# A change to a kernel

A Trainium2 kernel in raw Bass. Each change is traced through the code before it is run; then its result is given, and at the end why.

## The inputs

From the reference program:

~~~python
D_MODEL = 1024
BATCH = 1
SEQ = 1024
DEPTH = 1
N_META = 16
HEAD_DIM = 64
ATTN_HEADS = 8
ATTN_WIDTH = ATTN_HEADS * HEAD_DIM
CONV_WIDTH = D_MODEL - ATTN_WIDTH
CONV_GROUPS = CONV_WIDTH // HEAD_DIM
CONV_K = 3
BLOCK_Q = 128
N_EXPERT_GROUPS = 4
EXPERTS_PER_GROUP = 8
N_EXPERTS = N_EXPERT_GROUPS * EXPERTS_PER_GROUP
TOP_K = 2
D_EXPERT = 512
EXPERT_BLOCK = 128
EPS = 1e-6
MASK_VALUE = -1e30
SPLIT_SIZES = (ATTN_WIDTH, ATTN_WIDTH, ATTN_WIDTH, ATTN_HEADS, CONV_WIDTH, CONV_WIDTH, CONV_WIDTH)
PROJ_COLS = sum(SPLIT_SIZES)
SPLIT_POINTS = tuple(int(p) for p in np.cumsum(SPLIT_SIZES)[:-1])
kernel_name = "hymba_fox_shortconv_hiermoe_block"
_drawn_inputs = setup_inputs
def setup_inputs(seed: int = 0) -> dict:
    key = jax.random.key(seed)
    ks = jax.random.split(key, 20)
    def nrm(k, shape, scale):
        return jax.random.normal(k, shape, jnp.float32) * scale
    return {
        "x": nrm(ks[0], (BATCH, SEQ, D_MODEL), 1.0),
        "meta_tokens": nrm(ks[1], (N_META, D_MODEL), 1.0),
        "norm_mix_g": 1.0 + nrm(ks[2], (DEPTH, D_MODEL), 0.02),
        "w_in": nrm(ks[3], (DEPTH, D_MODEL, PROJ_COLS), D_MODEL ** -0.5),
        "b_forget": jax.random.uniform(ks[4], (DEPTH, ATTN_HEADS), jnp.float32, 1.0, 5.0),
        "q_norm_g": 1.0 + nrm(ks[5], (DEPTH, HEAD_DIM), 0.02),
        "k_norm_g": 1.0 + nrm(ks[6], (DEPTH, HEAD_DIM), 0.02),
        "conv_w": nrm(ks[7], (DEPTH, CONV_K, CONV_WIDTH), CONV_K ** -0.5),
        "attn_out_g": 1.0 + nrm(ks[8], (DEPTH, ATTN_WIDTH), 0.02),
        "conv_out_g": 1.0 + nrm(ks[9], (DEPTH, CONV_WIDTH), 0.02),
        "w_out": nrm(ks[10], (DEPTH, D_MODEL, D_MODEL), D_MODEL ** -0.5),
        "norm_ffn_g": 1.0 + nrm(ks[11], (DEPTH, D_MODEL), 0.02),
        "w_router_group": nrm(ks[12], (DEPTH, D_MODEL, N_EXPERT_GROUPS), D_MODEL ** -0.5),
        "b_router_group": nrm(ks[13], (DEPTH, N_EXPERT_GROUPS), 0.01),
        "w_router_expert": nrm(ks[14], (DEPTH, D_MODEL, N_EXPERTS), D_MODEL ** -0.5),
        "b_router_expert": nrm(ks[15], (DEPTH, N_EXPERTS), 0.01),
        "w_gate": nrm(ks[16], (DEPTH, N_EXPERTS, D_MODEL, D_EXPERT), D_MODEL ** -0.5),
        "w_up": nrm(ks[17], (DEPTH, N_EXPERTS, D_MODEL, D_EXPERT), D_MODEL ** -0.5),
        "w_down": nrm(ks[18], (DEPTH, N_EXPERTS, D_EXPERT, D_MODEL), D_EXPERT ** -0.5),
    }
def setup_inputs(seed=0):
    import zlib
    import numpy as np
    out = dict(_drawn_inputs(seed))
    spreads = {}
    factors = {'q_norm_g': 3.452,
     'k_norm_g': 3.147,
     'attn_out_g': 3.227,
     'conv_out_g': 3.105,
     'norm_ffn_g': 2.898,
     'b_router_group': 6.689,
     'b_router_expert': 5.342}
    for name, (base, spread) in spreads.items():
        noise = np.random.default_rng([zlib.crc32(name.encode()), seed]).standard_normal(out[name].shape)
        drawn = base * np.exp(spread * noise) if base else spread * noise
        out[name] = __import__('jax').numpy.asarray(drawn.astype(out[name].dtype))
    for name, factor in factors.items():
        out[name] = (out[name] * factor).astype(out[name].dtype)
    return out
~~~

## The kernel

This version passes the check below. Parts that the changes do not touch are left out, as marked.

~~~python
import concourse.bass as bass
from concourse import mybir
from contextlib import ExitStack
F32 = mybir.dt.float32
# ... lines 5 to 10 stand in the diff
P = 128
D = 1024
KT = D // P
T = 1024
NT = T // P
META = 16
KEYS = T + META
KPAD = KEYS + META
H = 8
HD = 64
AW = H * HD
CW = D - AW
CT = CW // P
AUG = HD + 2
NG = 4
NE = 32
EG = NE // NG
F = 512
FT = F // P
EPS = 1e-6
NEG = -1e30
MAX_OVER = 2 * T // P - 1
COLS = NE + MAX_OVER + 3
# ... lines 34 to 38 left out
BASE = 16512
class Plan:
    def __init__(self, nc, at, end):
        self.nc, self.at, self.end = nc, at, end
    def __call__(self, name, shape, dt=F32):
        n = 1
        for s in shape[1:]:
            n *= s
        size = n * (2 if dt == BF16 else 4)
        t = self.nc.alloc_sbuf_tensor_at(name, list(shape), dt, offset=self.at)
        self.at += -(-size // 32) * 32
        assert self.at <= self.end, (name, self.at, self.end)
        return t
# ... lines 52 to 84 left out
def groups(i):
    blocks = list(range(i + 2))
# ... lines 87 to 96 left out
def build(nc, x, meta, g_mix, w_in, b_forget, gq, gk, conv_w, g_attn, g_conv, w_out, g_ffn,
          w_rg, b_rg, w_re, b_re, w_gate, w_up, w_down, out):
    ctx = ExitStack()
    with ctx:
        def sem(name):
            return ctx.enter_context(nc.semaphore(name))
        top = BASE + 212800
        small = Plan(nc, BASE, BASE + 20000)
        ident = small("ident", [P, P])
# ... lines 106 to 118 left out
        gconvT = small("gconvT", [P, CT])
        convwT = small("convwT", [P, 3, CT])
        bf_b = small("bf_b", [P, H])
        gqk_b = small("gqk_b", [P, 2, HD])
        br_c = small("br_c", [NG + NE, 1])
        stat = small("stat", [P, 2, H])
        ms = small("ms", [P, 4])
        negmax = small("negmax", [P, 2])
        rowsum = small("rowsum", [P, 2, H])
        lT = small("lT", [P, T])
        logits = small("logits", [P, NT, NG + NE])
        tokcode = small("tokcode", [P, NT])
        gates = small("gates", [P, 2, NT])
        eps_b = small("eps_b", [P, 1])
        one_b = small("one_b", [P, 1])
        gtab = small("gtab", [P, COLS], I32)
        stab = small("stab", [P, COLS], I32)
        bexp = small("bexp", [P, COLS], I32)
        nblocks = small("nblocks", [P, 1], I32)
        idxg = small("idxg", [P, 2], I32)
        idxs = small("idxs", [P, 2], I32)
        A0 = small.at
        p = Plan(nc, A0, top)
        uT = p("uT", [P, KT, KEYS])
        ring_at = p.at
        win = p("win", [P, 3, KT, AW + H])
        conv = p("conv", [P, CT, T])
        v_at = p.at
        v = p("v", [P, NT + 1, AW])
        qT_at = p.at
        qT = p("qT", [P, H, T])
        kT = p("kT", [P, H, KPAD])
        kn_at = p.at
        c_ = Plan(nc, qT_at, kn_at)
        xin = c_("xin", [P, 2, D])
        hn = c_("hn", [P, 2, D])
        sqj = c_("sqj", [P, D])
# ... lines 156 to 193 left out
        oc = Plan(nc, ring_at, v_at)
        rowhot = oc("rowhot", [P, 2 * NT, P])
        colhot = oc("colhot", [P, 2 * NT, COLS])
        over = oc("over", [P, 2, NE])
        nover = oc("nover", [P, NE])
        cnt = oc("cnt", [P, NE])
        bcmp = oc("bcmp", [P, MAX_OVER + 3, NE])
        r8 = [oc(f"r8_{n}", [P, 2, NT]) for n in range(10)]
        r4 = [oc(f"r4_{n}", [P, NT, NG]) for n in range(2)]
        tabf = [oc(f"tabf_{n}", [P, COLS]) for n in range(3)]
        iotag = oc("iotag", [P, NG])
        w_ = Plan(nc, v_at, top)
# ... lines 206 to 224 stand in the diff
        ONE_BANK = NH - H - 1
        def pt_bank(n, no):
            return 6 if no % 2 == 0 or n >= ONE_BANK else 2
        big = ps[:, :, :].rearrange("p b n -> p (b n)")
        def buf(job, width, rows=P):
            at = 3 * 512 * side(job)
            return big[0:rows, at:at + width]
        dram_u2 = nc.dram_tensor("u2_rows", [T, D], F32).ap()
        dram_h1 = nc.dram_tensor("h1_rows", [T, D], F32).ap()
        ys = nc.dram_tensor("expert_rows", [2 * T, D], F32).ap()
# ... lines 235 to 270 left out
        rows_out = sem("u2_rows_out")
        h1_out = sem("h1_rows_out")
        gexp_ready = sem("gexp_ready")
        route_ready = sem("route_ready")
        gate_ask = sem("gate_ask")
        gate_exp = sem("gate_exp")
# ... lines 277 to 303 stand in the diff
            eng.wait_ge(used[side(job)], uses(job))
        toks = [NT] + list(range(NT))
        def rows(t):
# ... lines 307 to 312 stand in the diff
        def width(i):
            return KPAD if i == NT - 1 else META + P * (i + 1)
        def banks(i):
            return -(-width(i) // 512)
# ... lines 317 to 323 left out
        def _(sp):
            w_in_k = w_in.rearrange("(k p) c -> p k c", p=P)
            def load_x(n):
                t = toks[n]
                if n >= 2:
                    sp.wait_ge(hn_ready, n - 1)
                src = meta[:, :] if t == NT else x[P * t:P * (t + 1), :]
                sp.dma_start(xin[0:rows(t), n % 2, :], src).then_inc(x_in[n % 2], 16)
            def load_chunk(u):
                s = u % 3
                if u >= 3:
                    wait_made(sp, ("B", u - 3))
# ... lines 336 to 339 left out
                else:
                    col = (COL_V, AW, 0)[u - CT]
                    n = AW + H if col == COL_V else AW
                    sp.dma_start(win[:, s, :, 0:n], w_in_k[:, :, col:col + n]).then_inc(win_in[s], 16)
# ... lines 344 to 355 left out
            wait_made(sp, ("Q", NT - 1))
            sp.dma_start(wo[:, :, :], w_out.rearrange("(k p) c -> p k c", p=P)).then_inc(wo_in, 16)
            sp.dma_start(gffn_b[:, :], g_ffn.partition_broadcast(P)).then_inc(wo_in, 16)
            for i in range(NT):
                if i:
                    wait_used(sp, ("W", i - 1))
                sp.dma_start(xr[:, :], x[P * i:P * (i + 1), :]).then_inc(xr_in, 16)
            sp.wait_ge(pv_done, NH)
            def load_expert(e, s):
                sp.dma_start(wg[:, s, :, :], w_gate[e].rearrange("(k p) f -> p k f", p=P)).then_inc(wg_in[s], 16)
                sp.dma_start(wu[:, s, :, :], w_up[e].rearrange("(k p) f -> p k f", p=P)).then_inc(wu_in[s], 16)
                sp.dma_start(wd[:, s, :, :], w_down[e].rearrange("(k p) f -> p k f", p=P)).then_inc(wd_in[s], 16)
            load_expert(0, 0)
# ... lines 369 to 395 stand in the diff
            def then(ins):
                count[0] += 1
                ins.then_inc(pool_step, 1)
                pool.wait_ge(pool_step, count[0])
            for tile_, value in ((ident, 0.0), (identb, 0.0), (maskb, 0.0), (tri, 1.0), (tris, 1.0),
                                 (ones, 1.0), (sel, 0.0), (eps_b, EPS), (one_b, 1.0), (blockones, 0.0), (lf, 0.0), (fz, 0.0), (kn, 1.0), (qn, 1.0)):
                then(nc.gpsimd.memset(tile_[:], value))
            for tile_, op, fill in ((ident, ALU.not_equal, 1.0), (identb, ALU.not_equal, 1.0)):
# ... lines 404 to 434 left out
            pool.wait_ge(conv_done, CT)
            nc.gpsimd.memset(kT[:, :, KEYS:], 0.0).then_inc(consts, 1)
            for i in range(NT):
                wait_used(pool, ("W", i))
# ... lines 439 to 449 stand in the diff
                pool.wait_ge(idx_ready, s + 1)
                nc.gpsimd.indirect_dma_start(
                    out=xg[:, s, :], out_offset=None, in_=dram_u2[:, :],
# ... lines 453 to 484 stand in the diff
        def _(pe):
            mm = nc.tensor.matmul
            def start(job):
                if uses(job) > 1:
                    pe.wait_ge(used[side(job)], uses(job) - 1)
            def done(job, last):
                last.then_inc(made[side(job)], 1)
            def turn_x(t, n):
# ... lines 493 to 496 left out
                for k in range(KT):
                    last = nc.tensor.transpose(buf(job, KT * P)[:, P * k:P * k + r],
                                               hn[0:r, n % 2, P * k:P * (k + 1)], ident[0:r, 0:r])
# ... lines 500 to 503 left out
            def channels(kind, c):
# ... lines 505 to 507 left out
                n_chunk, size, at = (2, 512, META) if kind == "B" else (3, (T + 2) // 3, META - 2)
                for j in range(n_chunk):
                    for k in range(KT):
                        last = mm(ps[:, 3 * side(job) + j, 0:size], win[:, c % 3, k, P * sect:P * (sect + 1)],
                                  uT[:, k, at + size * j:at + size * (j + 1)], start=(k == 0), stop=(k == KT - 1))
                done(job, last)
            def conv_mean(c):
# ... lines 515 to 517 left out
                for j in range(2):
                    last = mm(ps[:, 3 * side(job) + j, :], blockones[:, :], ysq[:, 512 * j:512 * (j + 1)],
                              start=True, stop=True)
                done(job, last)
            def tokens(job, slot, n_chunk, size):
# ... lines 523 to 525 left out
                for j in range(n_chunk):
                    for k in range(KT):
                        last = mm(ps[0:rows(t), 3 * side(job) + j, 0:size], uT[:, k, a:b],
                                  win[:, slot, k, size * j:size * (j + 1)], start=(k == 0), stop=(k == KT - 1))
                done(job, last)
            def turn_heads(job, n):
# ... lines 532 to 534 left out
                src, at = (kn, toks.index(t)) if kind == "KT" else (qn, t)
                r = rows(t)
                for h in range(H):
                    last = nc.tensor.transpose(buf(job, H * P)[0:AUG, P * h:P * h + r], src[0:r, at % 2, h, :],
                                               ident[0:r, 0:r])
                done(job, last)
            def scores(n):
# ... lines 542 to 546 left out
                size = width(i) // banks(i)
# ... lines 548 to 550 left out
                at = META + P * i - size * b
                done(job, mm(ps[:, b0 + b, at:size], identb[:, :], maskb[:, 0:size - at], start=False, stop=True))
            def turn(n, g):
# ... lines 554 to 560 left out
                for m, j in enumerate(groups(heads[n][0])[g]):
                    at = max(0, META + P * (j - 1))
                    last = nc.tensor.transpose(ps[:, pt_bank(n, no), P * m:P * (m + 1)],
                                               probs[:, n % 2, at:at + P], ident[:, :])
                last.then_inc(pt_made, 1)
            def times_v(n, part, parts):
# ... lines 567 to 570 left out
                blocks = [(g, j) for g, js in enumerate(gs) for j in js]
                for g, j in blocks[len(blocks) * part // parts:len(blocks) * (part + 1) // parts]:
# ... lines 573 to 577 left out
                    last = mm(ps[a:a + HD, OB, P * (h // 2):P * (h // 2 + 1)], v[0:r, t, HD * h:HD * (h + 1)],
                              pT[0:r, n % 2, P * j:P * (j + 1)], start=(j == 0), stop=(j == i + 1))
                    if j == i + 1:
                        last.then_inc(pv_done, 1)
            def extra(kind, i):
# ... lines 583 to 585 left out
                if kind == "N":
                    pe.wait_ge(l2_ready, i + 1)
                    last = nc.tensor.transpose(ps[0:H, b0, 0:P], l2[:, :], ident[:, :])
                elif kind == "M":
# ... lines 590 to 592 left out
                    for c in range(CT):
                        last = mm(ps[:, b0, P * c:P * (c + 1)], sel[:, c, :], l2T[:, :], start=False,
                                  stop=(c == CT - 1))
                elif kind == "W":
# ... lines 597 to 600 left out
                    for j in range(2):
                        for k in range(KT):
                            lhs = aT[:, k, :] if k < CT else conv[:, k - CT, P * i:P * (i + 1)]
                            last = mm(ps[:, b0 + j, :], lhs, wo[:, k, 512 * j:512 * (j + 1)],
                                      start=(k == 0), stop=(k == KT - 1))
                elif kind == "U":
                    pe.wait_ge(u2_ready, i + 1)
                    for k in range(KT):
                        last = nc.tensor.transpose(buf(job, D)[:, P * k:P * (k + 1)], u2[:, P * k:P * (k + 1)],
                                                   ident[:, :])
                else:
                    wait_used(pe, ("U", i))
                    for k in range(KT):
                        last = mm(ps[0:NG + NE, b0, 0:P], wr[:, k, :], u2T[:, k, :], start=(k == 0),
# ... lines 615 to 652 left out
            wait_used(pe, ("KT", NT - 1))
# ... lines 654 to 677 left out
            for t in range(NT):
                last = nc.tensor.transpose(ps[:, 3 * side(job), (NG + NE) * t:(NG + NE) * (t + 1)],
                                           lT[0:NG + NE, P * t:P * (t + 1)], ident[0:NG + NE, 0:NG + NE])
            done(job, last)
# ... lines 682 to 685 left out
            mm(ps[:, b0, 0:NT * NE], tris[:, :], both[:, :, :].rearrange("p t e -> p (t e)"), start=True, stop=False)
            mm(ps[:, b0, 0:NT * NE], ones[:, :], prev[:, 0:NT, :].rearrange("p t e -> p (t e)"),
               start=False, stop=True)
            done(job, mm(ps[:, b0, NT * NE:(NT + 1) * NE], ones[:, :], prev[:, NT, :], start=True, stop=True))
            job = ("TABLE", 0)
            start(job)
            pe.wait_ge(gate_ask, 3)
            for m in range(2 * NT):
                last = mm(ps[:, 3 * side(job), 0:COLS], rowhot[:, m, :], colhot[:, m, :],
# ... lines 695 to 731 stand in the diff
            A = nc.scalar.activation
            def then(ins):
                count[0] += 1
                ins.then_inc(act_step, 1)
                act.wait_ge(act_step, count[0])
            def inv_root(dst, src, scale):
                then(A(dst, src, ACT.Ln, bias=eps_b[0:dst.shape[0], :], scale=scale))
                return A(dst, dst, ACT.Exp, scale=-0.5)
            nc.scalar.preload_act_table_set("natural_log_exp_and_others")
            act.wait_ge(consts, 1)
            for n, t in enumerate(toks):
# ... lines 743 to 747 left out
                inv_root(ms[0:r, n % 2:n % 2 + 1], ms[0:r, n % 2:n % 2 + 1], 1.0 / D).then_inc(rs_ready, 1)
            def conv_root(c):
# ... lines 750 to 753 left out
                A(rsb[:, :], buf(("R", c), T), ACT.Ln, bias=eps_b[:, :]).then_inc(used[side(("R", c))], 1)
                wait_used(act, ("R", c))
                count[0] -= 1
                A(rsb[:, :], rsb[:, :], ACT.Exp, scale=-0.5).then_inc(rsb_ready, 1)
            for c in range(CT):
# ... lines 759 to 763 left out
                A(csb[:, :].rearrange("p (j n) -> p j n", j=3), ps[:, b0:b0 + 3, 0:(T + 2) // 3],
                  ACT.Copy).then_inc(used[side(job)], 1)
# ... lines 766 to 769 left out
                A(ysq[:, :], conv[:, c, :], ACT.Square).then_inc(ysq_ready, 1)
            for n, t in enumerate(toks):
# ... lines 772 to 776 left out
                A(fz[0:r, t, :], ps[0:r, b0 + 1, AW - VC:VC], ACT.Copy).then_inc(used[side(job)], 1)
# ... lines 778 to 781 left out
            A(fe[:, :, :], fe[:, :, :], ACT.Ln, bias=one_b[:, :]).then_inc(fe_ready, 1)
            n = 0
            for job in JOBS:
                kind, t = job[0], job[1]
                if kind in ("K", "Q"):
# ... lines 787 to 790 left out
                    A(sq[0:r, :], ps[0:r, 3 * side(job), :], ACT.Square).then_inc(sq_ready, 1)
# ... lines 792 to 794 left out
                elif kind in ("KT", "QT"):
# ... lines 796 to 799 left out
                    dst = kT[0:AUG, :, slice(*u_cols(t))] if kind == "KT" else qT[0:AUG, :, P * t:P * (t + 1)]
                    A(dst, buf(job, H * P)[0:AUG, :].rearrange("p (h n) -> p h n", h=H)[:, :, 0:r],
                      ACT.Copy).then_inc(used[side(job)], 1)
            def evict(n):
                for g, js in enumerate(groups(heads[n][0])):
                    no = group_no(n, g)
                    if no % 2:
# ... lines 807 to 809 left out
                        A(pT[:, n % 2, P * js[0]:P * (js[-1] + 1)], ps[:, pt_bank(n, no), 0:P * len(js)],
                          ACT.Copy).then_inc(pt_out[1], 1)
            def extra(kind, i):
                if kind == "ASQ":
# ... lines 814 to 816 left out
                    A(asq[:, :], ot[:, :], ACT.Square).then_inc(asq_ready, 1)
                elif kind == "ARS":
# ... lines 819 to 822 left out
                    A(rsa[:, :], ps[:, 3 * side(job), :], ACT.Ln).then_inc(used[side(job)], 1)
                    wait_used(act, job)
                    A(rsa[:, :], rsa[:, :], ACT.Exp, scale=-0.5).then_inc(rsa_ready, 1)
                elif kind == "URS":
                    wait_used(act, ("W", i))
                    then(A(u2sq[:, :], h1b[:, :], ACT.Square, accum_out=ms[:, 2:3]))
                    inv_root(ms[:, 2:3], ms[:, 2:3], 1.0 / D).then_inc(u2rs_ready, 1)
                else:
# ... lines 831 to 834 left out
                    A(u2T[:, :, :].rearrange("p k n -> p (k n)"), buf(job, D), ACT.Copy).then_inc(used[side(job)], 1)
            extras = {1: "ASQ", 3: "ARS", 5: "URS", 6: "U"}
            for n, (i, h) in enumerate(heads):
# ... lines 838 to 840 left out
                if n >= 2:
                    last = len(groups(heads[n - 2][0])) - 1
                    act.wait_ge(pt_made, group_no(n - 2, last) + 1)
                job = ("S", i, h)
                A(probs[:, n % 2, 0:width(i)].rearrange("p (b n) -> p b n", b=banks(i)),
# ... lines 846 to 849 left out
            evict(NH - 1)
            for kind in ("ASQ", "ARS", "URS", "U"):
                extra(kind, NT - 1)
            act.wait_ge(gate_ask, 1)
# ... lines 854 to 877 stand in the diff
            V = nc.vector
            def then(ins):
                count[0] += 1
                ins.then_inc(dve_step, 1)
                dve.wait_ge(dve_step, count[0])
# ... lines 883 to 887 left out
            def take_turned(t):
# ... lines 889 to 891 left out
                V.tensor_tensor(uT[:, :, a:b], buf(job, KT * P).rearrange("p (k n) -> p k n", k=KT)[:, :, 0:r],
                                bc(gmixT[:, :], [P, KT, r]), ALU.mult).then_inc(used[side(job)], 1)
            for n, t in enumerate(toks):
# ... lines 895 to 898 left out
                V.tensor_scalar(hn[0:r, n % 2, :], xin[0:r, n % 2, :], ms[0:r, n % 2:n % 2 + 1], None,
                                ALU.mult).then_inc(hn_ready, 1)
# ... lines 901 to 905 left out
            def conv_norm(c):
                dve.wait_ge(rsb_ready, c + 1)
                V.scalar_tensor_tensor(conv[:, c, :], conv[:, c, :], gconvT[:, c:c + 1], rsb[:, :],
                                       ALU.mult, ALU.mult).then_inc(conv_done, 1)
            for c in range(CT):
# ... lines 911 to 914 left out
                V.tensor_tensor(uc[:, :].rearrange("p (j n) -> p j n", j=3), ps[:, b0:b0 + 3, 0:(T + 2) // 3],
                                csb[:, :].rearrange("p (j n) -> p j n", j=3), ALU.mult).then_inc(used[side(job)], 1)
# ... lines 917 to 923 left out
                V.tensor_tensor(y, y, buf(job, T), ALU.mult).then_inc(used[side(job)], 1)
# ... lines 925 to 931 left out
            V.scalar_tensor_tensor(fe[:, :, :], fz[:, :, :], -1.0, fz[:, :, :], ALU.mult, ALU.max).then_inc(f_ready, 1)
# ... lines 933 to 951 left out
            for kind, t in [j for j in JOBS if j[0] in ("K", "Q")]:
# ... lines 953 to 956 left out
                V.tensor_reduce(stat[0:r, n % 2, :], sq[0:r, :].rearrange("p (h d) -> p h d", h=H), AX.X,
                                ALU.add).then_inc(ss_ready, 1)
                at = toks.index(t) if kind == "K" else t
                dst = (kn if kind == "K" else qn)[0:r, at % 2, :, :]
                if at >= 2:
                    wait_made(dve, ("KT", toks[at - 2]) if kind == "K" else ("QT", at - 2))
# ... lines 963 to 967 left out
                src = ps[0:r, 3 * side(job), :].rearrange("p (h d) -> p h d", h=H)
                V.tensor_tensor(dst[:, :, 0:HD], src, bc(stat[0:r, n % 2, :], [r, H, HD]),
                                ALU.mult).then_inc(used[side(job)], 1)
                wait_used(dve, job)
                if kind == "Q":
                    V.tensor_tensor(dst[:, :, 0:HD], dst[:, :, 0:HD],
                                    gqk_b[:, 0, :].unsqueeze(1).broadcast_to([P, H, HD]),
                                    ALU.mult).then_inc(kn_ready, 1)
                else:
                    dve.sem_inc(kn_ready, 1)
                n += 1
            def extra(kind, i):
                if kind == "O":
# ... lines 981 to 984 left out
                    V.tensor_tensor(l2[:, :], rowsum[:, i % 2, :], rowsum[:, i % 2, :],
                                    ALU.mult).then_inc(l2_ready, 1)
# ... lines 987 to 990 left out
                elif kind == "M":
# ... lines 992 to 994 left out
                    V.tensor_tensor(aT[:, :, :].rearrange("p k n -> p (k n)"), ot[:, :], rsa[:, :],
                                    ALU.mult).then_inc(aT_ready, 1)
                elif kind == "W":
# ... lines 998 to 1002 left out
                    V.tensor_tensor(h1b[:, :], buf(job, D), xr[:, :], ALU.add).then_inc(used[side(job)], 1)
                elif kind == "U2":
                    dve.wait_ge(u2rs_ready, i + 1)
                    if i:
                        dve.wait_ge(rows_out, 16 * i)
                        wait_made(dve, ("U", i - 1))
                    V.scalar_tensor_tensor(u2[:, :], h1b[:, :], ms[:, 2:3], gffn_b[:, :], ALU.mult,
                                           ALU.mult).then_inc(u2_ready, 1)
                else:
                    job = ("L", i)
                    wait_made(dve, job)
                    V.tensor_scalar(lT[0:NG + NE, P * i:P * (i + 1)], ps[0:NG + NE, 3 * side(job), 0:P],
                                    br_c[:, :], None, ALU.add).then_inc(used[side(job)], 1)
# ... lines 1016 to 1075 left out
            V.tensor_tensor(r4[0][:, :, :], gl, bc(gmax, [P, NT, NG]), ALU.subtract).then_inc(gate_ask, 1)
# ... lines 1077 to 1103 left out
            then(V.tensor_reduce(nover[:, :], c7, AX.X, ALU.add))
            then(V.tensor_copy(over[:, 0, :], nover[:, :]))
            cur = 0
            for d in (1, 2, 4, 8, 16):
                then(V.tensor_copy(over[:, 1 - cur, 0:d], over[:, cur, 0:d]))
                then(V.tensor_tensor(over[:, 1 - cur, d:], over[:, cur, d:], over[:, cur, 0:NE - d], ALU.add))
                cur = 1 - cur
            end = over[:, cur, :]
            begin = over[:, 1 - cur, :]
            NX = COLS - NE
            then(V.tensor_tensor(bcmp[:, 0:NX, :], end.unsqueeze(1).broadcast_to([P, NX, NE]),
                                 bc(iota128[:, 0:NX], [P, NX, NE]), ALU.is_le))
# ... lines 1116 to 1122 stand in the diff
                then(V.tensor_reduce(ovs[:, k, :], et[:, :, :], AX.X, ALU.add))
            lim1 = lim.unsqueeze(1).broadcast_to([P, 16, 7])
            c16 = t256[:, :, 8:15]
            flat = r8[4][:, :, :].rearrange("p k t -> p (k t)")
            then(V.tensor_tensor(c16, bc(flat, [P, 16, 7]), lim1, ALU.is_ge))
            then(V.tensor_reduce(r8[5][:, :, :].rearrange("p k t -> p (k t)"), c16, AX.X, ALU.add))
            then(V.scalar_tensor_tensor(row, jblk, -float(P), rank, ALU.mult, ALU.add))
            then(V.tensor_scalar(gt0, jblk, 0.0, None, ALU.is_gt))
            then(V.scalar_tensor_tensor(col, jblk, float(NE - 1), ovs, ALU.add, ALU.add))
            then(V.tensor_tensor(col, col, r8[3][:, :, :], ALU.subtract))
            then(V.tensor_tensor(col, col, gt0, ALU.mult))
            then(V.tensor_tensor(col, col, r8[3][:, :, :], ALU.add))
# ... lines 1135 to 1137 left out
            for k in range(2):
                for t in range(NT):
                    m = NT * k + t
                    V.tensor_scalar(rowhot[:, m, :], iota128[:, :], row[:, k, t:t + 1], None, ALU.is_equal)
                    ins = V.tensor_scalar(colhot[:, m, :], iota128[:, 0:COLS], col[:, k, t:t + 1],
                                          code[:, k, t:t + 1], ALU.is_equal, ALU.mult)
# ... lines 1144 to 1147 left out
            V.tensor_copy(c, buf(job, COLS)).then_inc(used[side(job)], 1)
            wait_used(dve, job)
            then(V.tensor_scalar(pad, c, 0.5, float(NOWHERE), ALU.is_lt, ALU.mult))
            then(V.scalar_tensor_tensor(pad, c, -1.0, pad, ALU.add, ALU.add))
            V.tensor_copy(stab[:, :], pad)
# ... lines 1153 to 1176 stand in the diff
          "b_router_expert", "w_gate", "w_up", "w_down"]
def kernel(**inputs):
    import numpy as _np
    import concourse.bacc as _bacc
    from concourse import mybir as _mybir
# ... lines 1182 to 1194 left out
~~~

## The check

Each version is built for the chip and then run in the instruction-level simulator with its race detector on. The run must end, and the outputs must be finite and agree with the reference within bounds. A version can fail by a data race, a semaphore race, a deadlock, NaN or inf, wrong values, a read of memory that it has not written, or a refusal by the build. The simulator fills memory that was never written with NaN and refuses most reads of bytes that still belong to an earlier tile.

## Change 1, to the kernel above

~~~diff
--- before.py
+++ after.py
@@ -5,6 +5,7 @@
 BF16 = mybir.dt.bfloat16
 I32 = mybir.dt.int32
 U32 = mybir.dt.uint32
+F32R = mybir.dt.float32r
 ALU = mybir.AluOpType
 ACT = mybir.ActivationFunctionType
 AX = mybir.AxisListType
@@ -206,19 +207,23 @@
         wg = w_("wg", [P, 2, KT, F])
         wu = w_("wu", [P, 2, KT, F])
         wd = w_("wd", [P, 2, FT, D])
-        e_ = Plan(nc, oc.at, v_at)
+        raw = {"g": wg, "u": wu, "d": wd}
+        f_ = Plan(nc, A0, v_at - 4 * (2 * 2 * D))
+        sil = f_("sil", [P, F])
+        hid = f_("hid", [P, F])
+        xh = f_("xh", [P, KT, P], F32R)
+        xl = f_("xl", [P, KT, P], F32R)
+        hh = f_("hh", [P, FT, P], F32R)
+        hl = f_("hl", [P, FT, P], F32R)
+        wh = f_("wh", [P, 2, KT, F], F32R)
+        wl = f_("wl", [P, 2, KT, F], F32R)
+        e_ = Plan(nc, v_at - 4 * (2 * 2 * D), v_at)
         xg = e_("xg", [P, 2, D])
         yb = e_("yb", [P, 2, D])
-        f_ = Plan(nc, A0, ring_at)
-        xT = f_("xT", [P, KT, P])
-        sil = f_("sil", [P, F])
-        hid = f_("hid", [P, F])
-        hidT = f_("hidT", [P, FT, P])
-        g_ = Plan(nc, f_.at, ring_at)
-        h1t = g_("h1t", [P, 2, D])
         l_ = Plan(nc, v_at, top)
-        y0 = l_("y0", [P, 2, D])
-        y1 = l_("y1", [P, 2, D])
+        h1t = l_("h1t", [P, NT, D])
+        y0 = l_("y0", [P, NT, D])
+        y1 = l_("y1", [P, NT, D])
         ps = ctx.enter_context(nc.psum_tensor("ps", [P, 8, 512], F32))
         OB = 7
         NH = H * NT
@@ -277,27 +282,27 @@
         wg_in = [sem("wg_in_0"), sem("wg_in_1")]
         wu_in = [sem("wu_in_0"), sem("wu_in_1")]
         wd_in = [sem("wd_in_0"), sem("wd_in_1")]
-        g_done = sem("g_done")
-        u_done = sem("u_done")
-        y_done = [sem("y_done_0"), sem("y_done_1")]
         xg_in = [sem("xg_in_0"), sem("xg_in_1")]
         x_turned = sem("x_turned")
-        xT_dve = sem("xT_dve")
-        xT_act = sem("xT_act")
+        xh_ready = sem("xh_ready")
+        xl_ready = sem("xl_ready")
+        w_high = {m: sem(f"high_parts_{m}") for m in "gud"}
+        w_low = {m: sem(f"low_parts_{m}") for m in "gud"}
+        w_used = sem("halves_used")
         sil_ready = sem("sil_ready")
         hid_ready = sem("hid_ready")
         hid_turned = sem("hid_turned")
-        hidT_ready = sem("hidT_ready")
-        yb_dve = sem("yb_dve")
-        yb_act = sem("yb_act")
+        hh_ready = sem("hh_ready")
+        hl_ready = sem("hl_ready")
+        y_taken = sem("y_taken")
         ys_out = [sem("ys_out_0"), sem("ys_out_1")]
         idx_ready = sem("idx_ready")
         pool_pass = sem("pool_pass")
         yb_free = sem("yb_free")
         all_out = sem("all_expert_rows_out")
-        y_in = [sem("y_in_0"), sem("y_in_1")]
+        y_in = sem("y_in")
         fin_ready = sem("fin_ready")
-        fin_out = [sem("fin_out_0"), sem("fin_out_1")]
+        fin_out = sem("fin_out")
         def wait_made(eng, job):
             eng.wait_ge(made[side(job)], uses(job))
         def wait_used(eng, job):
@@ -307,6 +312,17 @@
             return META if t == NT else P
         def u_cols(t):
             return (0, META) if t == NT else (META + P * t, META + P * (t + 1))
+        w_in_sems = {"g": wg_in, "u": wu_in, "d": wd_in}
+        def used_after(m, b):
+            if m == "last d":
+                return 6 * b + 6
+            if isinstance(b, int) and b == 0 and m != "d":
+                return {"g": 2, "u": 4}[m]
+            return 6 * b + {"g": 0, "u": 2, "d": 10}[m]
+        def half(t, s, n):
+            size = KT * F // 2
+            k = t[:, s, :, :].rearrange("p k f -> p (k f)")
+            return k[:, size * n:size * (n + 1)]
         heads = [(i, h) for i in range(NT) for h in range(H)]
         qk = [("K", t) for t in toks] + [("Q", t) for t in range(NT)]
         NPAR = 12
@@ -369,27 +385,19 @@
             wait_used(sp, ("W", NT - 1))
             load_expert(1, 1)
             sp.wait_ge(route_ready, 1)
-            nb = sp.value_load(nblocks[0:1, 0:1], min_val=NE, max_val=NE + MAX_OVER)
+            nb = sp.value_load(nblocks[0:1, 0:1], min_val=NE, max_val=NE + MAX_OVER + 1)
             with sp.Fori(2, nb, 2) as i:
                 for s in range(2):
                     e = sp.value_load(bexp[0:1, bass.ds(i + s, 1)], min_val=0, max_val=NE - 1)
-                    sp.wait_ge(g_done, i + s - 1)
-                    sp.dma_start(wg[:, s, :, :], w_gate[bass.ds(e, 1)].rearrange("o (k p) f -> p (o k) f", p=P)
-                                 ).then_inc(wg_in[s], 16)
-                    sp.wait_ge(u_done, i + s - 1)
-                    sp.dma_start(wu[:, s, :, :], w_up[bass.ds(e, 1)].rearrange("o (k p) f -> p (o k) f", p=P)
-                                 ).then_inc(wu_in[s], 16)
-                    sp.wait_ge(y_done[s], i // 2)
-                    sp.dma_start(wd[:, s, :, :], w_down[bass.ds(e, 1)].rearrange("o (k p) f -> p (o k) f", p=P)
-                                 ).then_inc(wd_in[s], 16)
+                    for m, src in (("g", w_gate), ("u", w_up), ("d", w_down)):
+                        sp.wait_ge(w_low[m], 2 * (i + s) - 2)
+                        sp.dma_start(raw[m][:, s, :, :], src[bass.ds(e, 1)].rearrange("o (k p) f -> p (o k) f", p=P)
+                                     ).then_inc(w_in_sems[m][s], 16)
             sp.wait_ge(all_out, 1)
             for t in range(NT):
-                s = t % 2
-                if t >= 2:
-                    sp.wait_ge(fin_out[s], 16 * (t // 2))
                 for dst, src in ((h1t, dram_h1[P * t:P * (t + 1), :]), (y0, ys[P * t:P * (t + 1), :]),
                                  (y1, ys[T + P * t:T + P * (t + 1), :])):
-                    sp.dma_start(dst[:, s, :], src).then_inc(y_in[s], 16)
+                    sp.dma_start(dst[:, t, :], src).then_inc(y_in, 16)
         @block.gpsimd
         def _(pool):
             count = [0]
@@ -439,11 +447,11 @@
                 pool.dma_start(dram_h1[P * i:P * (i + 1), :], h1b[:, :]).then_inc(h1_out, 16)
                 pool.wait_ge(u2_ready, i + 1)
                 pool.dma_start(dram_u2[P * i:P * (i + 1), :], u2[:, :]).then_inc(rows_out, 16)
-            pool.wait_ge(rows_out, 16 * NT)
-            pool.wait_ge(route_ready, 1)
             nc.gpsimd.memset(xg[:], 0.0).then_inc(pool_step, 1)
             count[0] += 1
             pool.wait_ge(pool_step, count[0])
+            pool.wait_ge(rows_out, 16 * NT)
+            pool.wait_ge(route_ready, 1)
             last_token, last_row = pool.to_reg(T - 1), pool.to_reg(2 * T - 1)
             for s in range(2):
                 nc.gpsimd.tensor_copy(idxg[:, s:s + 1], gtab[:, s:s + 1]).then_inc(idx_ready, 1)
@@ -453,32 +461,33 @@
                     in_offset=bass.IndirectOffsetOnAxis(ap=idxg[:, s:s + 1].bitcast(U32), axis=0),
                     bounds_check=last_token, oob_is_err=False).then_inc(xg_in[s], 16)
                 pool.sem_inc(yb_free, 1)
-            nb = pool.value_load(nblocks[0:1, 0:1], min_val=NE, max_val=NE + MAX_OVER)
-            with pool.Fori(0, nb, 2) as i:
+            nb = pool.value_load(nblocks[0:1, 0:1], min_val=NE, max_val=NE + MAX_OVER + 1)
+            def gather(b, s):
+                pool.wait_ge(x_turned, b - 1)
+                nc.gpsimd.tensor_copy(idxg[:, s:s + 1], gtab[:, bass.ds(b, 1)]).then_inc(idx_ready, 1)
+                pool.wait_ge(idx_ready, 2 * b - 1)
+                pool.sem_inc(pool_pass, 1)
+                nc.gpsimd.indirect_dma_start(
+                    out=xg[:, s, :], out_offset=None, in_=dram_u2[:, :],
+                    in_offset=bass.IndirectOffsetOnAxis(ap=idxg[:, s:s + 1].bitcast(U32), axis=0),
+                    bounds_check=last_token, oob_is_err=False).then_inc(xg_in[s], 16)
+            def scatter(b, s, n_idx):
+                nc.gpsimd.tensor_copy(idxs[:, s:s + 1], stab[:, bass.ds(b, 1)]).then_inc(idx_ready, 1)
+                pool.wait_ge(idx_ready, n_idx)
+                pool.wait_ge(y_taken, b + 2)
+                pool.sem_inc(pool_pass, 1)
+                nc.gpsimd.indirect_dma_start(
+                    out=ys[:, :], in_=yb[:, s, :], in_offset=None,
+                    out_offset=bass.IndirectOffsetOnAxis(ap=idxs[:, s:s + 1].bitcast(U32), axis=0),
+                    bounds_check=last_row, oob_is_err=False).then_inc(ys_out[s], 16)
+                pool.wait_ge(ys_out[s], 16 * ((b - s) // 2 + 1))
+                pool.sem_inc(yb_free, 1)
+            with pool.Fori(0, nb - 2, 2) as i:
                 for s in range(2):
-                    nc.gpsimd.tensor_copy(idxs[:, s:s + 1], stab[:, bass.ds(i + s, 1)]).then_inc(idx_ready, 1)
-                    pool.wait_ge(idx_ready, 2 * (i + s) + 3)
-                    pool.wait_ge(yb_dve, i + s + 2)
-                    pool.wait_ge(yb_act, i + s + 2)
-                    pool.sem_inc(pool_pass, 1)
-                    nc.gpsimd.indirect_dma_start(
-                        out=ys[:, :], in_=yb[:, s, :], in_offset=None,
-                        out_offset=bass.IndirectOffsetOnAxis(ap=idxs[:, s:s + 1].bitcast(U32), axis=0),
-                        bounds_check=last_row, oob_is_err=False).then_inc(ys_out[s], 16)
-                    pool.wait_ge(x_turned, i + s + 1)
-                    nc.gpsimd.tensor_copy(idxg[:, s:s + 1], gtab[:, bass.ds(i + s + 2, 1)]).then_inc(idx_ready, 1)
-                    pool.wait_ge(idx_ready, 2 * (i + s) + 4)
-                    pool.sem_inc(pool_pass, 1)
-                    nc.gpsimd.indirect_dma_start(
-                        out=xg[:, s, :], out_offset=None, in_=dram_u2[:, :],
-                        in_offset=bass.IndirectOffsetOnAxis(ap=idxg[:, s:s + 1].bitcast(U32), axis=0),
-                        bounds_check=last_token, oob_is_err=False).then_inc(xg_in[s], 16)
-                    pool.wait_ge(ys_out[s], 16 * (i // 2 + 1))
-                    pool.sem_inc(yb_free, 1)
-            pairs = (nb + 1) // 2
+                    gather(i + s + 2, s)
+                    scatter(i + s, s, 2 * (i + s) + 4)
             for s in range(2):
-                pool.wait_ge(ys_out[s], 16 * pairs)
-                pool.wait_ge(xg_in[s], 16 * pairs + 16)
+                scatter(nb - 2 + s, s, 2 * nb - 1 + s)
             pool.wait_ge(h1_out, 16 * NT)
             pool.sem_inc(all_out, 1)
         @block.tensor
@@ -695,37 +704,58 @@
                           start=(m == 0), stop=(m == 2 * NT - 1))
             done(job, last)
             pe.wait_ge(route_ready, 1)
-            nb = pe.value_load(nblocks[0:1, 0:1], min_val=NE, max_val=NE + MAX_OVER)
-            with pe.Fori(0, nb, 2) as i:
+            nb = pe.value_load(nblocks[0:1, 0:1], min_val=NE, max_val=NE + MAX_OVER + 1)
+            def turn_tokens(b, s):
+                pe.wait_ge(xg_in[s], 16 * ((b - s) // 2 + 1))
+                for k in range(KT):
+                    last = nc.tensor.transpose(big[:, P * k:P * (k + 1)], xg[:, s, P * k:P * (k + 1)], ident[:, :])
+                last.then_inc(x_turned, 1)
+            def product(m, b, slot, first):
+                if first:
+                    pe.wait_ge(xl_ready, b + 1)
+                for n in range(2):
+                    pe.wait_ge(w_low[m], 2 * b + n + 1)
+                    for k in range(KT // 2 * n, KT // 2 * (n + 1)):
+                        o = ps[:, 2 if m == "g" else 3, :]
+                        mm(o, xh[:, k, :], wh[:, slot, k, :], start=(k == 0), stop=False)
+                        mm(o, xh[:, k, :], wl[:, slot, k, :], start=False, stop=False)
+                        last = mm(o, xl[:, k, :], wh[:, slot, k, :], start=False, stop=(k == KT - 1))
+                    last.then_inc(w_used, 1)
+            def turn_hidden(b):
+                pe.wait_ge(hid_ready, b + 1)
+                for k in range(FT):
+                    last = nc.tensor.transpose(ps[:, 4, P * k:P * (k + 1)], hid[:, P * k:P * (k + 1)], ident[:, :])
+                last.then_inc(hid_turned, 1)
+            def down(b, slot):
+                pe.wait_ge(hl_ready, b + 1)
+                pe.wait_ge(y_taken, b + 1)
+                for n in range(2):
+                    pe.wait_ge(w_low["d"], 2 * b + n + 1)
+                    for k in range(FT // 2 * n, FT // 2 * (n + 1)):
+                        for j in range(2):
+                            o, r = ps[:, 5 + j, :], 2 * k + j
+                            mm(o, hh[:, k, :], wh[:, slot, r, :], start=(k == 0), stop=False)
+                            mm(o, hh[:, k, :], wl[:, slot, r, :], start=False, stop=False)
+                            last = mm(o, hl[:, k, :], wh[:, slot, r, :], start=False, stop=(k == FT - 1))
+                    last.then_inc(w_used, 1)
+            def blocks(b, s, more):
+                pe.wait_ge(sil_ready, b + 1)
+                product("g", b + 1, s, True)
+                turn_hidden(b)
+                product("u", b + 1, 1 - s, False)
+                if more:
+                    turn_tokens(b + 2, s)
+                down(b, s)
+            turn_tokens(0, 0)
+            product("g", 0, 0, True)
+            product("u", 0, 1, False)
+            turn_tokens(1, 1)
+            with pe.Fori(0, nb - 2, 2) as i:
                 for s in range(2):
-                    pair = i // 2 + 1
-                    pe.wait_ge(xg_in[s], 16 * pair)
-                    for k in range(KT):
-                        last = nc.tensor.transpose(big[:, P * k:P * (k + 1)], xg[:, s, P * k:P * (k + 1)], ident[:, :])
-                    last.then_inc(x_turned, 1)
-                    pe.wait_ge(wg_in[s], 16 * pair)
-                    pe.wait_ge(xT_dve, i + s + 1)
-                    pe.wait_ge(xT_act, i + s + 1)
-                    for k in range(KT):
-                        last = mm(ps[:, 2, :], xT[:, k, :], wg[:, s, k, :], start=(k == 0), stop=(k == KT - 1))
-                    last.then_inc(g_done, 1)
-                    pe.wait_ge(wu_in[s], 16 * pair)
-                    for k in range(KT):
-                        last = mm(ps[:, 3, :], xT[:, k, :], wu[:, s, k, :], start=(k == 0), stop=(k == KT - 1))
-                    last.then_inc(u_done, 1)
-                    pe.wait_ge(hid_ready, i + s + 1)
-                    for k in range(FT):
-                        last = nc.tensor.transpose(ps[:, 4, P * k:P * (k + 1)], hid[:, P * k:P * (k + 1)], ident[:, :])
-                    last.then_inc(hid_turned, 1)
-                    pe.wait_ge(wd_in[s], 16 * pair)
-                    pe.wait_ge(hidT_ready, i + s + 1)
-                    pe.wait_ge(yb_dve, i + s + 1)
-                    pe.wait_ge(yb_act, i + s + 1)
-                    for j in range(2):
-                        for k in range(FT):
-                            last = mm(ps[:, 5 + j, :], hidT[:, k, :], wd[:, s, k, 512 * j:512 * (j + 1)],
-                                      start=(k == 0), stop=(k == FT - 1))
-                    last.then_inc(y_done[s], 1)
+                    blocks(i + s, s, True)
+            blocks(nb - 2, 0, False)
+            turn_hidden(nb - 1)
+            down(nb - 1, 1)
         @block.scalar
         def _(act):
             count = [0]
@@ -854,24 +884,53 @@
             A(r4[0][:, :, :], r4[0][:, :, :], ACT.Exp)
             A(r8[0][:, 0, :], r8[0][:, 0, :], ACT.Exp).then_inc(gate_exp, 1)
             act.wait_ge(route_ready, 1)
-            nc.scalar.sem_inc(yb_act, 1)
-            nb = act.value_load(nblocks[0:1, 0:1], min_val=NE, max_val=NE + MAX_OVER)
-            with act.Fori(0, nb, 2) as i:
+            nc.scalar.sem_inc(y_taken, 1)
+            nb = act.value_load(nblocks[0:1, 0:1], min_val=NE, max_val=NE + MAX_OVER + 1)
+            def high_x(b):
+                act.wait_ge(x_turned, b + 1)
+                A(xh[:, :, :].rearrange("p k n -> p (k n)"), big[:, 0:D], ACT.Copy).then_inc(xh_ready, 1)
+            def high(m, b, s, slot, after):
+                act.wait_ge(w_in_sems[m][s], 16 * ((b - s) // 2 + 1))
+                for n in range(2):
+                    if after is not None:
+                        act.wait_ge(w_used, after - 5 + n)
+                    A(half(wh, slot, n), half(raw[m], s, n), ACT.Copy).then_inc(w_high[m], 1)
+            def silu(b):
+                act.wait_ge(w_used, used_after("g", b))
+                A(sil[:, :], ps[:, 2, :], ACT.Silu).then_inc(sil_ready, 1)
+            def high_hidden(b):
+                act.wait_ge(hid_turned, b + 1)
+                A(hh[:, :, :].rearrange("p k n -> p (k n)"), ps[:, 4, :], ACT.Copy).then_inc(hh_ready, 1)
+            def take_y(b, s, after):
+                act.wait_ge(w_used, after)
+                act.wait_ge(yb_free, b + 1)
+                A(yb[:, s, :], big[:, 5 * 512:7 * 512], ACT.Copy).then_inc(y_taken, 1)
+            def blocks(b, s, more):
+                high("u", b + 1, 1 - s, 1 - s, used_after("u", b + 1))
+                high_hidden(b)
+                silu(b + 1)
+                high("d", b, s, s, used_after("d", b))
+                if more:
+                    high_x(b + 2)
+                    high("g", b + 2, s, 1 - s, used_after("g", b + 2))
+                take_y(b, s, used_after("d", b))
+            high_x(0)
+            high("g", 0, 0, 0, None)
+            high("u", 0, 0, 1, None)
+            silu(0)
+            high("g", 1, 1, 0, used_after("g", 1))
+            high_x(1)
+            with act.Fori(0, nb - 2, 2) as i:
                 for s in range(2):
-                    act.wait_ge(x_turned, i + s + 1)
-                    A(xT[:, KT // 2:, :].rearrange("p k n -> p (k n)"), ps[:, 1, :], ACT.Copy).then_inc(xT_act, 1)
-                    act.wait_ge(g_done, i + s + 1)
-                    A(sil[:, :], ps[:, 2, :], ACT.Silu).then_inc(sil_ready, 1)
-                    act.wait_ge(hid_turned, i + s + 1)
-                    A(hidT[:, :, :].rearrange("p k n -> p (k n)"), ps[:, 4, :], ACT.Copy).then_inc(hidT_ready, 1)
-                    act.wait_ge(y_done[s], i // 2 + 1)
-                    act.wait_ge(yb_free, i + s + 1)
-                    A(yb[:, s, 512:], ps[:, 6, :], ACT.Copy).then_inc(yb_act, 1)
+                    blocks(i + s, s, True)
+            blocks(nb - 2, 0, False)
+            high_hidden(nb - 1)
+            high("d", nb - 1, 1, 1, used_after("last d", nb - 1))
+            take_y(nb - 1, 1, used_after("last d", nb - 1))
             for t in range(NT):
                 act.wait_ge(fin_ready, t + 1)
-                act.dma_start(out[P * t:P * (t + 1), :], h1t[:, t % 2, :]).then_inc(fin_out[t % 2], 16)
-            for s in range(2):
-                act.wait_ge(fin_out[s], 16 * (NT // 2))
+                act.dma_start(out[P * t:P * (t + 1), :], h1t[:, t, :]).then_inc(fin_out, 16)
+            act.wait_ge(fin_out, 16 * NT)
         @block.vector
         def _(dve):
             count = [0]
@@ -1116,7 +1175,8 @@
             then(V.tensor_reduce(tabf[0][:, 0:NX], bcmp[:, 0:NX, :], AX.X, ALU.add))
             V.tensor_scalar(bexp[:, NE:], tabf[0][:, 0:NX], float(NE - 1), None, ALU.min)
             V.tensor_copy(bexp[:, 0:NE], iota128[:, 0:NE])
-            V.tensor_scalar(nblocks[:, :], end[:, NE - 1:NE], float(NE), None, ALU.add)
+            then(V.tensor_scalar(nblocks[:, :], end[:, NE - 1:NE], float(NE + 1), None, ALU.add))
+            V.tensor_scalar(nblocks[:, :], nblocks[:, :], -2, None, ALU.bitwise_and)
             then(V.tensor_tensor(begin, end, nover[:, :], ALU.subtract))
             for k, one in ((0, one0), (1, one1)):
                 then(V.tensor_tensor(et[:, :, :], one[:, :, :], begin.unsqueeze(1).broadcast_to([P, NT, NE]), ALU.mult))
@@ -1153,24 +1213,50 @@
             then(V.tensor_scalar(hi, c, T + 0.5, -float(T), ALU.is_gt, ALU.mult))
             V.tensor_tensor(gtab[:, :], pad, hi, ALU.add).then_inc(route_ready, 1)
             dve.wait_ge(route_ready, 1)
-            dve.sem_inc(yb_dve, 1)
-            nb = dve.value_load(nblocks[0:1, 0:1], min_val=NE, max_val=NE + MAX_OVER)
-            with dve.Fori(0, nb, 2) as i:
+            nb = dve.value_load(nblocks[0:1, 0:1], min_val=NE, max_val=NE + MAX_OVER + 1)
+            def rest(dst, src, high_part):
+                return V.tensor_tensor(dst, src, high_part.bitcast(F32), ALU.subtract)
+            def low_x(b):
+                dve.wait_ge(xh_ready, b + 1)
+                rest(xl[:, :, :].rearrange("p k n -> p (k n)"), big[:, 0:D],
+                     xh[:, :, :].rearrange("p k n -> p (k n)")).then_inc(xl_ready, 1)
+            def low(m, b, s, slot):
+                for n in range(2):
+                    dve.wait_ge(w_high[m], 2 * b + n + 1)
+                    rest(half(wl, slot, n), half(raw[m], s, n), half(wh, slot, n)).then_inc(w_low[m], 1)
+            def hidden(b):
+                dve.wait_ge(sil_ready, b + 1)
+                dve.wait_ge(w_used, used_after("u", b))
+                V.tensor_tensor(hid[:, :], sil[:, :], ps[:, 3, :], ALU.mult).then_inc(hid_ready, 1)
+            def low_hidden(b):
+                dve.wait_ge(hh_ready, b + 1)
+                rest(hl[:, :, :].rearrange("p k n -> p (k n)"), ps[:, 4, :],
+                     hh[:, :, :].rearrange("p k n -> p (k n)")).then_inc(hl_ready, 1)
+            def blocks(b, s, more):
+                low("u", b + 1, 1 - s, 1 - s)
+                low_hidden(b)
+                low("d", b, s, s)
+                hidden(b + 1)
+                if more:
+                    low_x(b + 2)
+                    low("g", b + 2, s, 1 - s)
+            low_x(0)
+            low("g", 0, 0, 0)
+            low("u", 0, 0, 1)
+            hidden(0)
+            low("g", 1, 1, 0)
+            low_x(1)
+            with dve.Fori(0, nb - 2, 2) as i:
                 for s in range(2):
-                    dve.wait_ge(x_turned, i + s + 1)
-                    V.tensor_copy(xT[:, 0:KT // 2, :].rearrange("p k n -> p (k n)"), ps[:, 0, :]).then_inc(xT_dve, 1)
-                    dve.wait_ge(sil_ready, i + s + 1)
-                    dve.wait_ge(u_done, i + s + 1)
-                    V.tensor_tensor(hid[:, :], sil[:, :], ps[:, 3, :], ALU.mult).then_inc(hid_ready, 1)
-                    dve.wait_ge(y_done[s], i // 2 + 1)
-                    dve.wait_ge(yb_free, i + s + 1)
-                    V.tensor_copy(yb[:, s, 0:512], ps[:, 5, :]).then_inc(yb_dve, 1)
+                    blocks(i + s, s, True)
+            blocks(nb - 2, 0, False)
+            low_hidden(nb - 1)
+            low("d", nb - 1, 1, 1)
             for t in range(NT):
-                s = t % 2
-                dve.wait_ge(y_in[s], 48 * (t // 2 + 1))
-                then(V.scalar_tensor_tensor(h1t[:, s, :], y0[:, s, :], gates[:, 0, t:t + 1], h1t[:, s, :],
+                dve.wait_ge(y_in, 48 * (t + 1))
+                then(V.scalar_tensor_tensor(h1t[:, t, :], y0[:, t, :], gates[:, 0, t:t + 1], h1t[:, t, :],
                                             ALU.mult, ALU.add))
-                V.scalar_tensor_tensor(h1t[:, s, :], y1[:, s, :], gates[:, 1, t:t + 1], h1t[:, s, :],
+                V.scalar_tensor_tensor(h1t[:, t, :], y1[:, t, :], gates[:, 1, t:t + 1], h1t[:, t, :],
                                        ALU.mult, ALU.add).then_inc(fin_ready, 1)
 _ORDER = ["x", "meta_tokens", "norm_mix_g", "w_in", "b_forget", "q_norm_g", "k_norm_g", "conv_w", "attn_out_g",
           "conv_out_g", "w_out", "norm_ffn_g", "w_router_group", "b_router_group", "w_router_expert",
~~~

### Trace

1. The hunks in order.
   - `F32R` is added.
   - SBUF: `f_` runs from A0 to `v_at - 16384` with sil, hid, xh/xl, hh/hl, wh/wl. `xg`/`yb` move to the last 16384 bytes below `v_at`. `h1t`, `y0`, `y1` become NT slots each at `v_at`.
   - Semaphores: `w_high`, `w_low`, `w_used`, `y_taken` and others are new. `y_in` and `fin_out` become single.
   - Helpers `used_after` and `half`.
   - SP: weight loads are gated by `w_low`, and the final loads are ungated.
   - Pool: the `xg` memset is earlier; gather and scatter are split.
   - PE: three-term products, software-pipelined. Banks 0-1, 2, 3, 4, 5-6.
   - ACT makes high parts, silu and y. DVE makes `nblocks` even, the low parts and hid.
   - The final sum uses slot t and `y_in`.

2. Space.
   - `f_` needs 2048+2048+4096+4096+2048+2048+32768+32768 = 81920 bytes.
   - `uT` is 33280, `win` 49920 and `conv` 16384, so A0 to `v_at` is 99584. Less 16384 leaves 83200, which is 1280 spare.
   - `l_` needs 3·32768 = 98304, the same as wg+wu+wd at `v_at`.
   - Both fit.

3. Does the early memset of `xg` hit live data?
   - `xg` is exactly `conv[:, 0:2, :]`. Its last PE reader is the ("W", 7) product.
   - Pool has passed `pool.wait_ge(u2_ready, i + 1)` for i = 7. That follows URS, which waits ("W", 7) used, so conv is dead.
   - The printed `oc` tables take about 16 KB from `ring_at`, and `xg` starts at `ring_at` + 49920, so they are clear of it. Where left-out buffers such as `both` and `prev` lie cannot be seen.

4. Operands.
   - ACT Copy writes F32R, and DVE subtracts `high_part.bitcast(F32)` from F32 and writes F32R. Each matmul then has F32R on both sides, with N = 512, one bank.
   - The DVE low parts of x and of hidden read only one tensor from PSUM, the other being SBUF. That respects the Trainium skill's PSUM page, which allows a VectorE instruction at most one PSUM tensor input.
   - `nblocks` is I32, written under `then`, then ANDed with -2. A result of (end + 33) & -2 is even, at most 48. The Trainium skill's page on DVE scalar operands says raw-bit mode passes bits exactly.
   - Index 47 lies inside COLS = 50.

5. `w_used` counts. PE order is g0 (1,2), u0 (3,4), g1 (5,6), u1 (7,8), d0 (9,10), g2 (11,12), u2 (13,14), d1 (15,16).
   - `used_after`: g1 = 6, u1 = 8, d0 = 10, g2 = 12. These agree. "last d" with b = nb-1 gives 6nb; the loop and tail give 4 + 6(nb-1) + 2 = 6nb.
   - Slots alternate 0,1,0,1,0,1,0,1, so the previous user of a slot ends at after-4, with halves after-5 and after-4. `act.wait_ge(w_used, after - 5 + n)` matches each half. For g1 it waits 1, then 2.
   - For down, r = 2k+j indexes the flat offset 1024k + 512j of `wd`, which is right.

6. Could the raw weights be overwritten early? Block b in slot s replaces block b-2, whose two low halves bring `w_low[m]` to 2(b-2)+2 = 2b-2. `sp.wait_ge(w_low[m], 2 * (i + s) - 2)` is that number, and low itself waits on high, so both readers are done.

7. PSUM and small tiles.
   - Banks 0-1: `turn_tokens(b+2)` follows product g(b+1), which waited `xl_ready` b+2; both readers are past.
   - Bank 2: PE waits `sil_ready` b+1 before g(b+1).
   - Bank 3: `turn_hidden(b)` waits `hid_ready` b+1 before u(b+1).
   - Bank 4: `down(b)` waits `hl_ready` before the next turn.
   - Banks 5-6: `y_taken` starts at 1, and `down(b)` waits b+1.
   - `xh` is rewritten after `x_turned` b+3, which PE raises after u(b+1). `sil` is rewritten after `hid_turned` b+1, hence after `hidden(b)`.
   - Each reuse has an edge, since matmuls complete in program order per the Trainium skill's TensorE page.

8. Deadlock? Trip b = 0.
   - ACT high u1 needs `w_used` 3,4, which is u0. PE g1 needs `sil_ready` 1 and low g1, both prior. `turn_hidden(0)` needs `hidden(0)`, prior. ACT silu(1) needs 6, high d0 needs 5,6, and DVE `hidden(1)` needs 8.
   - `high_x(2)` needs gather 2, which needs `x_turned` 1. High g2 needs 7,8. `take_y(0)` needs 10 and `yb_free` 1.
   - The middle trip shifts every number by 6. The tail, `blocks(nb - 2, 0, False)`, asks for nothing of block nb.
   - Pool `idx_ready`: 2 at entry; gather(2) waits 3, scatter(0) waits 4, gather(3) waits 5. After the loop it is 2nb-2, and the last scatters wait 2nb-1 and 2nb. No cycle appears.

9. Index tiles and yb. `idxs[s]` is reused only after `pool.wait_ge(ys_out[s], ...)`, `idxg[s]` only after `x_turned` b-1. `yb_free` reaches b+1 once scatter(b-2) lands. These close.

10. Final stage, SP side. After `all_out`, SP runs t = 0..7 and for each issues three loads, `.then_inc(y_in, 16)`, with no wait between iterations. The removed line `sp.wait_ge(fin_out[s], 16 * (t // 2))` took the gate with it. So 24 DMAs, 384 increments in all, can be in flight on one semaphore. The slots are distinct and all scatters have landed, so the destinations themselves are safe.

11. Final stage, DVE side. `dve.wait_ge(y_in, 48 * (t + 1))` waits 48 for t = 0. Must those 48 come from the loads of t = 0?
    - The Trainium skill's DMA page says a DMA runs on up to 16 engines finishing independently, each posting +1, and that two DMAs in flight sharing one semaphore let a wait pass before the earlier one has fully landed.
    - Here 40 increments from t = 0 plus 8 early ones from t = 1 also reach 48, while part of `y1[:, 0, :]` is unwritten. The same holds at t = 3 (192). Only t = 7 (384 = all) is unambiguous.
    - Being on one SP queue does not order completion, by the same page.
    - In the earlier code each `y_in[s]` had only three loads outstanding, all of which were waited for. The change loses that.

12. Does `fin_out` share the fault? `act.wait_ge(fin_out, 16 * NT)` waits for the total of 128, so no other set of increments can meet it. It closes.

13. Weighing. The pipelined loop balances in counts, banks and slots. The fault is the shared `y_in`: intermediate waits of 48 to 336 can be met by increments of later loads. It is structural, present on every run. A premature read of `y0` or `y1` would be its consequence, so the semaphore race is the forecast; the unseen buffer layout is the lesser risk.

Verdict before the run: it fails with a semaphore race (chance of passing: 8 in 100).

### Result

The version failed with a semaphore race.

~~~text
SemaphoreRace: DVE (I-5821) waits for semaphore $178 y_in >= 48, which can be met by SP (I-304) (incremented it to 16), SP (I-305) (incremented it to 32), SP (I-306) (incremented it to 48) and also by SP (I-318) (incremented it to 240), SP (I-319) (incremented it to 256), SP (I-320) (incremented it to 272): on hardware the wait may pass after either.
~~~

## Why change 1 failed

Another version passed the same check. Against the failing version (the hunks that bear on the fault; 10 others are left out):

~~~diff
--- before.py
+++ after.py
@@ -300,7 +300,7 @@
         pool_pass = sem("pool_pass")
         yb_free = sem("yb_free")
         all_out = sem("all_expert_rows_out")
-        y_in = sem("y_in")
+        y_in = [sem(f"y_in_{t}") for t in range(NT)]
         fin_ready = sem("fin_ready")
         fin_out = sem("fin_out")
         def wait_made(eng, job):
@@ -397,7 +397,7 @@
             for t in range(NT):
                 for dst, src in ((h1t, dram_h1[P * t:P * (t + 1), :]), (y0, ys[P * t:P * (t + 1), :]),
                                  (y1, ys[T + P * t:T + P * (t + 1), :])):
-                    sp.dma_start(dst[:, t, :], src).then_inc(y_in, 16)
+                    sp.dma_start(dst[:, t, :], src).then_inc(y_in[t], 16)
         @block.gpsimd
         def _(pool):
             count = [0]
@@ -1246,14 +1246,14 @@
             hidden(0)
             low("g", 1, 1, 0)
             low_x(1)
-            with dve.Fori(0, nb - 2, 2) as i:
+            with dve.Fori(0, last, 2) as i:
                 for s in range(2):
                     blocks(i + s, s, True)
-            blocks(nb - 2, 0, False)
-            low_hidden(nb - 1)
-            low("d", nb - 1, 1, 1)
+            blocks(last, 0, False)
+            low_hidden(last + 1)
+            low("d", last + 1, 1, 1)
             for t in range(NT):
-                dve.wait_ge(y_in, 48 * (t + 1))
+                dve.wait_ge(y_in[t], 48)
                 then(V.scalar_tensor_tensor(h1t[:, t, :], y0[:, t, :], gates[:, 0, t:t + 1], h1t[:, t, :],
                                             ALU.mult, ALU.add))
                 V.scalar_tensor_tensor(h1t[:, t, :], y1[:, t, :], gates[:, 1, t:t + 1], h1t[:, t, :],
~~~

The rule comes from the message and the Trainium skill's DMA page: a wait needs one possible set of increments, and loads in flight together on one semaphore give that only for a wait on their whole total.

The change issues all loads with `sp.dma_start(dst[:, t, :], src).then_inc(y_in, 16)`. Between iterations it drops `sp.wait_ge(fin_out[s], 16 * (t // 2))`. Eight tiles by three loads make 24 loads and 384 increments, all issuable before the first lands. The wait `dve.wait_ge(y_in, 48 * (t + 1))` is 48 at t = 0. I-304 to I-306 bring the count to 16, 32 and 48, so they are tile 0's loads. I-318, at 240, is the fifteenth load: `y1` of t = 4. I-319 and I-320 (256, 272) are `h1t` and `y0` of t = 5. Any three completed loads meet the wait.

The kernel before the change had one semaphore per parity, and `fin_out` held back the next user.

`y_in = [sem(f"y_in_{t}") for t in range(NT)]`, `.then_inc(y_in[t], 16)` and `dve.wait_ge(y_in[t], 48)` cure it: only three loads touch each semaphore, and the wait takes their whole total.

On a chip the result could be wrong. The page says completion is not FIFO per issuing engine and reports stale partitions from a shared semaphore, so DVE could combine unlanded rows (not run).

The trace in hindsight. Steps 10 and 11 decided it: 24 ungated loads on one `y_in`, and a wait of 48 that other tiles' increments can meet. The message confirms this and goes further than the trace's mix of t = 0 and t = 1, naming loads of t = 4 and t = 5.

Step 8 is false in "The middle trip shifts every number by 6". Only the `w_used` values rise by 6 per block; `sil_ready`, `x_turned` and `yb_free` in that list rise by 1. The no-cycle finding survives.

Step 3 left open where unprinted buffers lie. The printed hunks do not show whether the passing version keeps the early memset and the space plan, so that doubt stays open. They do show that it keeps the single `fin_out`, as step 12 closed it.

To carry over. When a change removes the wait that limited loads in flight and merges their semaphores, check each intermediate wait: unless it equals the total of every increment on that semaphore that is ordered neither after the wait nor after the increments that it counts, give each in-flight slot its own.
